# A change to a kernel

A Trainium2 kernel in Tile. Each change is traced through the code before it is run; then its result is given, and at the end why.

## The reference

~~~python
import jax, jax.numpy as jnp
from jax import lax
import numpy as np
D_MODEL = 1024
BATCH = 1
SEQ = 1024
DEPTH = 1
CHUNK = 64
Q_BLOCK = 128
MLA_HEADS = 8
QK_NOPE_DIM = 64
QK_ROPE_DIM = 32
V_HEAD_DIM = 64
Q_LORA_RANK = 384
KV_LORA_RANK = 256
MLA_WIDTH = MLA_HEADS * V_HEAD_DIM
ROPE_THETA = 10000.0
POOL_WINDOWS = (2, 4, 8, 16)
POOL_GROUPS = len(POOL_WINDOWS)
POOL_WIDTH = D_MODEL // 2
POOL_GROUP_DIM = POOL_WIDTH // POOL_GROUPS
N_BRANCHES = 2
EPS = 1e-6
IN_SIZES = (Q_LORA_RANK, KV_LORA_RANK, QK_ROPE_DIM, MLA_WIDTH, POOL_WIDTH, POOL_WIDTH, N_BRANCHES * D_MODEL)
IN_SPLITS = tuple(int(s) for s in np.cumsum(IN_SIZES)[:-1])
IN_TOTAL = int(sum(IN_SIZES))
kernel_name = "hybrid_mla_pool_gated_block"
def rms_norm(x, g):
    xf = x.astype(jnp.float32)
    y = xf * lax.rsqrt(jnp.mean(xf * xf, axis=-1, keepdims=True) + EPS)
    return (y * g.astype(jnp.float32)).astype(x.dtype)
def rope_tables(seq):
    half = QK_ROPE_DIM // 2
    inv_freq = ROPE_THETA ** (-jnp.arange(half, dtype=jnp.float32) / half)
    ang = jnp.arange(seq, dtype=jnp.float32)[:, None] * inv_freq[None, :]
    return jnp.cos(ang), jnp.sin(ang)
def apply_rope(x, cos, sin):
    xf = x.astype(jnp.float32)
    x1, x2 = jnp.split(xf, 2, axis=-1)
    out = jnp.concatenate([x1 * cos - x2 * sin, x1 * sin + x2 * cos], axis=-1)
    return out.astype(x.dtype)
def mla_attention(zq, zkv, zkr, q_norm, w_uq, kv_norm, w_ukv):
    b, s, _ = zq.shape
    cos, sin = rope_tables(s)
    c_q = rms_norm(zq, q_norm)
    q = jnp.einsum('bsr,rhd->bshd', c_q, w_uq)
    q_nope = q[..., :QK_NOPE_DIM]
    q_rope = apply_rope(q[..., QK_NOPE_DIM:], cos[None, :, None, :], sin[None, :, None, :])
    c_kv = rms_norm(zkv, kv_norm)
    kv = jnp.einsum('bsr,rhd->bshd', c_kv, w_ukv)
    k_nope = kv[..., :QK_NOPE_DIM]
    v = kv[..., QK_NOPE_DIM:]
    k_rope = apply_rope(zkr, cos[None], sin[None])
    scale = (QK_NOPE_DIM + QK_ROPE_DIM) ** -0.5
    key_chunk = jnp.arange(s) // CHUNK
    n_blocks = s // Q_BLOCK
    def one_block(i):
        start = i * Q_BLOCK
        qn = lax.dynamic_slice_in_dim(q_nope, start, Q_BLOCK, axis=1)
        qr = lax.dynamic_slice_in_dim(q_rope, start, Q_BLOCK, axis=1)
        sc = (jnp.einsum('bqhd,bkhd->bhqk', qn, k_nope).astype(jnp.float32)
              + jnp.einsum('bqhr,bkr->bhqk', qr, k_rope).astype(jnp.float32)) * scale
        q_chunk = (start + jnp.arange(Q_BLOCK)) // CHUNK
        mask = key_chunk[None, :] <= q_chunk[:, None]
        sc = jnp.where(mask[None, None], sc, -jnp.inf)
        p = jax.nn.softmax(sc, axis=-1).astype(v.dtype)
        return jnp.einsum('bhqk,bkhd->bqhd', p, v)
    o = lax.map(one_block, jnp.arange(n_blocks))
    o = jnp.transpose(o, (1, 0, 2, 3, 4)).reshape(b, s, MLA_WIDTH)
    return o
def multiscale_pool(u, pool_w, pool_scale):
    b, s, _ = u.shape
    uf = u.astype(jnp.float32)
    csum = jnp.cumsum(uf, axis=1)
    t = jnp.arange(s)
    outs = []
    for gi, w in enumerate(POOL_WINDOWS):
        sl = slice(gi * POOL_GROUP_DIM, (gi + 1) * POOL_GROUP_DIM)
        cg = csum[..., sl]
        shifted = jnp.pad(cg, ((0, 0), (w, 0), (0, 0)))[:, :s]
        count = jnp.minimum(t + 1, w).astype(jnp.float32)[None, :, None]
        d = (cg - shifted) / count - uf[..., sl]
        outs.append(jnp.einsum('bsc,cd->bsd', d, pool_w[gi].astype(jnp.float32)))
    y = jnp.concatenate(outs, axis=-1) * pool_scale.astype(jnp.float32)
    return y.astype(u.dtype)
def setup_inputs(seed: int = 0) -> dict:
    key = jax.random.key(seed)
    ks = jax.random.split(key, 14)
    f = jnp.float32
    def nrm(k, shape, fan_in):
        return jax.random.normal(k, shape, f) * (fan_in ** -0.5)
    return {
        "x": jax.random.normal(ks[0], (BATCH, SEQ, D_MODEL), f),
        "norm_in": 1.0 + 0.02 * jax.random.normal(ks[1], (D_MODEL,), f),
        "w_in": nrm(ks[2], (D_MODEL, IN_TOTAL), D_MODEL),
        "q_norm": 1.0 + 0.02 * jax.random.normal(ks[3], (Q_LORA_RANK,), f),
        "w_uq": nrm(ks[4], (Q_LORA_RANK, MLA_HEADS, QK_NOPE_DIM + QK_ROPE_DIM), Q_LORA_RANK),
        "kv_norm": 1.0 + 0.02 * jax.random.normal(ks[5], (KV_LORA_RANK,), f),
        "w_ukv": nrm(ks[6], (KV_LORA_RANK, MLA_HEADS, QK_NOPE_DIM + V_HEAD_DIM), KV_LORA_RANK),
        "pool_w": nrm(ks[7], (POOL_GROUPS, POOL_GROUP_DIM, POOL_GROUP_DIM), POOL_GROUP_DIM),
        "pool_scale": 1.0 + 0.02 * jax.random.normal(ks[8], (POOL_WIDTH,), f),
        "w_branch_attn": nrm(ks[9], (MLA_WIDTH, D_MODEL), MLA_WIDTH),
        "w_branch_pool": nrm(ks[10], (POOL_WIDTH, D_MODEL), POOL_WIDTH),
        "w_out": nrm(ks[11], (D_MODEL, D_MODEL), D_MODEL),
        "norm_final": 1.0 + 0.02 * jax.random.normal(ks[12], (D_MODEL,), f),
    }
def reference(x, norm_in, w_in, q_norm, w_uq, kv_norm, w_ukv, pool_w, pool_scale,
              w_branch_attn, w_branch_pool, w_out, norm_final):
    h = x
    for _ in range(DEPTH):
        hn = rms_norm(h, norm_in)
        z = jnp.einsum('bsd,de->bse', hn, w_in)
        zq, zkv, zkr, g_attn, u_pool, g_pool, g_merge = jnp.split(z, IN_SPLITS, axis=-1)
        y_attn = mla_attention(zq, zkv, zkr, q_norm, w_uq, kv_norm, w_ukv) * jax.nn.silu(g_attn)
        y_pool = multiscale_pool(u_pool, pool_w, pool_scale) * jax.nn.silu(g_pool)
        a = jnp.einsum('bsc,cd->bsd', y_attn, w_branch_attn)
        p = jnp.einsum('bsc,cd->bsd', y_pool, w_branch_pool)
        gate_a, gate_p = jnp.split(jax.nn.sigmoid(g_merge.astype(jnp.float32)).astype(h.dtype), 2, axis=-1)
        merged = gate_a * a + gate_p * p
        h = h + jnp.einsum('bsd,de->bse', merged, w_out)
    return rms_norm(h, norm_final)
_drawn_inputs = setup_inputs
def setup_inputs(seed=0):
    import zlib
    import numpy as np
    out = dict(_drawn_inputs(seed))
    spreads = {}
    factors = {'norm_in': 6.459, 'q_norm': 8.0, 'kv_norm': 8.0, 'pool_scale': 8.0, 'norm_final': 2.891}
    for name, (base, spread) in spreads.items():
        noise = np.random.default_rng([zlib.crc32(name.encode()), seed]).standard_normal(out[name].shape)
        drawn = base * np.exp(spread * noise) if base else spread * noise
        out[name] = __import__('jax').numpy.asarray(drawn.astype(out[name].dtype))
    for name, factor in factors.items():
        out[name] = (out[name] * factor).astype(out[name].dtype)
    return out
~~~

## The kernel

This version passes the check below. Parts that the changes do not touch are left out, as marked.

~~~python
from contextlib import ExitStack
import concourse.bass as bass
import concourse.tile as tile
from concourse import mybir
from concourse._compat import with_exitstack
from concourse.masks import make_identity
F32 = mybir.dt.float32
F32R = mybir.dt.float32r
AF = mybir.ActivationFunctionType
ALU = mybir.AluOpType
AX = mybir.AxisListType
P = 128
T = 1024
D = 1024
EPS = 1e-6
HEADS = 8
QK_DIM = 96
Q_RANK = 384
# ... lines 19 to 25 stand in the diff
        self.make, self.tag, self.real = make, tag, None
        self.writes, self.reads = [], []
        self.users = 0
        self.placed = None
    def get(self):
        if self.real is None:
            self.real = self.make()
        return self.real
class View:
    def __init__(self, buf, p0, p1, c0, c1, conv=()):
        self.buf, self.box, self.conv = buf, (p0, p1, c0, c1), conv
    def __getitem__(self, key):
        p0, p1, c0, c1 = self.box
        ps, cs = key
        a, b, _ = ps.indices(p1 - p0)
        c, d, _ = cs.indices(c1 - c0)
        return View(self.buf, p0 + a, p0 + b, c0 + c, c0 + d, self.conv)
# ... lines 43 to 45 left out
    def via(self, f):
        return View(self.buf, *self.box, self.conv + (f,))
    def f32(self):
        return self.via(lambda a: a.bitcast(F32))
# ... lines 50 to 55 left out
def real(x):
    return x.ap() if isinstance(x, View) else x
# ... lines 58 to 61 left out
class Plan:
    def __init__(self):
        self.ops = []
        self.bufs = {}
    def add(self, eng, emit, cost, reads, writes, nbytes=0):
        op = Op()
        op.eng, op.emit, op.cost, op.bytes = eng, emit, cost, nbytes
# ... lines 69 to 94 left out
    def order(self):
# ... lines 96 to 105 left out
        ready = {e: [] for e in engines}
        at = {e: 0.0 for e in engines}
# ... lines 108 to 115 left out
        while len(done) < total:
            best = None
            for e in engines:
# ... lines 119 to 132 left out
                if able:
                    first = min(a[0] for a in able)
# ... lines 135 to 171 left out
def hybrid_block_kernel(
# ... lines 173 to 182 left out
    w_p: bass.AP,
    w_ba: bass.AP,
    w_bp: bass.AP,
# ... lines 186 to 192 left out
):
# ... lines 194 to 197 left out
    pp = ctx.enter_context(tc.tile_pool(name="pp", bufs=1, space=bass.MemoryType.PSUM))
    plan = Plan()
    uid = [0]
    def buf(tag, cols, dt, name):
        uid[0] += 1
# ... lines 203 to 208 stand in the diff
        return View(b, 0, P, 0, cols)
    def dram(rows, name):
        b = Buf(lambda: tc.dram_tile([rows, T], F32, name=name), None)
        return View(b, 0, rows, 0, T)
    def t32(name):
        return buf("t", T, F32, name)
    def tr(name):
        return buf("t", T, F32R, name)
    def psum(v):
# ... lines 218 to 228 stand in the diff
            for o, a in seq:
                nc.tensor.transpose(real(o), real(a), real(ident))
        plan.add("PE", emit, 109.0 * len(seq), [m[1] for m in seq] + [ident], [m[0] for m in seq])
    def act(o, x, func, scale=1.0, bias=None, acc=None):
        def emit():
            kw = {} if bias is None else {"bias": real(bias)}
            if acc is not None:
                kw["accum_out"] = real(acc)
            nc.scalar.activation(real(o), real(x), func, scale=real(scale), **kw)
        c = 0.8333 * x.n + (52 if psum(x) else 94)
        c += 93 * len(views(scale, bias, acc))
        plan.add("ACT", emit, c, views(x, scale, bias), views(o, acc))
    def acopy(o, x):
        plan.add(
            "ACT",
            lambda: nc.scalar.copy(real(o), real(x)),
            0.8333 * x.n + (52 if psum(x) else 94),
            [x],
            [o],
# ... lines 248 to 254 stand in the diff
        if eng == "POOL":
            c = 1.0 * a.n + 90
        elif psum(a):
            c = 1.0417 * a.n + 68 + 62 * len(views(s1, s2))
        else:
            c = 0.521 * a.n + 68 + 62 * len(views(s1, s2))
        def emit():
            if op1 is None:
                e.tensor_scalar(real(o), real(a), real(s1), None, op0)
            else:
                e.tensor_scalar(real(o), real(a), real(s1), real(s2), op0, op1)
        plan.add(eng, emit, c, views(a, s1, s2), [o])
    def stt(o, a, s, b, op0, op1):
        c = 1.0417 * a.n + 68 + 62 * len(views(s))
        plan.add(
            "DVE",
            lambda: nc.vector.scalar_tensor_tensor(real(o), real(a), real(s), real(b), op0, op1),
            c,
            views(a, s, b),
            [o],
        )
# ... lines 276 to 278 left out
        plan.add("DVE", lambda: nc.vector.tensor_copy(real(o), real(a)), 0.521 * a.n + 68, [a], [o])
# ... lines 280 to 294 left out
    def dma(o, x):
        v = o if isinstance(o, View) else x
        p0, p1, c0, c1 = v.box
        plan.add(
            "SP",
            lambda: nc.sync.dma_start(real(o), real(x)),
            450,
            views(x),
            views(o),
            (p1 - p0) * (c1 - c0) * 4,
        )
    def split(h, l, x, eng="DVE"):
        acopy(h, x)
        tt(l, x, h.f32(), ALU.subtract, eng)
    def split_tile(x):
        h, l = tr("hi"), tr("lo")
        split(h, l, x)
        return h, l
    class Acc:
        def __init__(self, kind):
            if kind == "s":
                t = buf("s", T, F32, "ps")
                self.halves = [t[:, :512], t[:, 512:]]
                self.spans = [(t, 0, T)]
            else:
                self.halves = [buf(c, 512, F32, "pb") for c in kind]
                self.spans = [(t, 512 * i, 512 * i + 512) for i, t in enumerate(self.halves)]
    KINDS = ["s", "s", "pp", "of"]
    kind_at = [0]
    def next_acc():
# ... lines 325 to 337 stand in the diff
    memset(ones, 1.0)
    warm = const(1, F32, "warm")
    act(warm, ones, AF.Square)
    vec = const(17, F32, "vec")
    dma(vec, vecs)
    gin = [vec[:, k : k + 1] for k in range(8)]
    gq = [vec[:, 8 + k : 9 + k] for k in range(3)]
    gkv = [vec[:, 11 + k : 12 + k] for k in range(2)]
    pscale = [vec[:, 13 + k : 14 + k] for k in range(4)]
    plan.add("POOL", lambda: make_identity(nc, real(ident)), 500, [], [ident])
# ... lines 348 to 354 stand in the diff
    def cell(n=1):
        a = small_at[0]
        small_at[0] += n
        return small[:, a : a + n]
    ring = {}
    def cell_of(tag, n, i):
        if (tag, i % n) not in ring:
            ring[tag, i % n] = cell()
        return ring[tag, i % n]
    kr_d = [dram(32, f"kr_d{i}") for i in range(2)]
# ... lines 365 to 372 stand in the diff
            self.tag = raw_tag[0]
        def load(self):
            if self.src is None:
                return
            self.raw = buf(self.tag, 1024, F32, "wr")
            n = self.kt * self.width
            o = self.raw[:, :n]
            if self.kt > 1:
                o = o.via(lambda a: a.rearrange("p (k c) -> p k c", k=self.kt))
            dma(o, self.src)
        def split(self):
# ... lines 384 to 398 stand in the diff
            lo = t.via(lambda a: k3(a)[:, :, 32:64])
            acopy(hi, r)
            plan.ops[-1].cost = 310
            tt(lo, r, hi.f32(), ALU.subtract)
            plan.ops[-1].cost = 335
            self.h = [t[:, 64 * k : 64 * k + 64] for k in range(8)]
    items = []
    at = [0]
    def add(src, width, kt, run):
        items.append(Item(src, width, kt, run))
    def step(n=1):
        for _ in range(n):
            i = at[0]
            at[0] += 1
            if i + 1 < len(items):
                items[i + 1].split()
            if i + 2 < len(items):
                items[i + 2].load()
            items[i].run(items[i])
    xs = []
    sums = {}
    def add_square(key, sq):
        if key in sums:
            tt(sums[key], sums[key], sq, ALU.add, "POOL")
        else:
            sums[key] = sq
    pre = buf("f", 512, F32, "pre")
    for _ in range(WARM):
        mms([(pre, zero[:, :P], zero, True, True)])
        plan.ops[-1].cost = 427
    zq_acc = [Acc("s"), Acc("s"), Acc("pp")]
    def start_loads(k):
        w = t32("wq")
        x = t32("x")
        for a in range(0, T, 512 if k == 0 else T):
            b = a + (512 if k == 0 else T)
            dma(x[:, a:b], xT[k][:, a:b])
            if a == 0:
                dma(w[:, :Q_RANK], w_q[k])
        return w, x
# ... lines 439 to 474 stand in the diff
        dma(xt, xr[128 * i : 128 * i + 128, :])
        act(xt, xt, AF.Square, acc=v_tok[:, i : i + 1])
    for j in range(16):
        memset(icount[:, j : j + 1], 1.0 / (j + 1))
    cos, sin = t32("cos"), t32("sin")
    state = {}
    def evac_latent(acc, g, key):
        z, sq = t32("z"), t32("zsq")
        for ps, a, b in acc.spans:
            act(sq[:, a:b], ps, AF.Square)
            ts(z[:, a:b], ps, g, None, ALU.mult)
        add_square(key, sq)
        return z
    def col_sum(key):
        acc = next_acc()
        sq = sums.pop(key)
        mms([(acc.halves[0][:, c : c + 1], sq[:, 128 * c : 128 * c + 128], ones, True, True) for c in range(8)])
        plan.ops[-1].cost = 16 * 107
        return acc.halves[0][:, 0:8]
# ... lines 494 to 497 left out
        acc = next_acc()
# ... lines 499 to 517 left out
        for ps, a, b in facc.spans:
            tt(z[:, a:b], z[:, a:b], ps, ALU.mult)
        return split_tile(z)
    def run_zkv(j):
        def run(it):
            acc = Acc("of") if j == 0 else next_acc()
            if j == 0:
                for c in range(3):
                    zq.append(evac_latent(zq_acc[c], gq[c], "q"))
            prod(acc, it.h, it.l, xs)
            zkv.append(evac_latent(acc, gkv[j], "kv"))
            if j == 0:
                ts(v_tok, v_tok, 1.0 / D, EPS, ALU.mult, ALU.add)
                inv_sqrt(r_tok, v_tok)
            else:
                a = spread(r_tok)
                r = t32("rstd")
                for ps, c, d in a.spans:
                    acopy(r[:, c:d], ps)
                state["r"] = r
                norm_tok("q", QK_DIM / Q_RANK, QK_DIM * EPS)
        return run
    def run_kr(it):
        acc = next_acc()
# ... lines 542 to 548 stand in the diff
            )
        f = spread(f_tok["q"])
        norm_tok("kv", 1.0 / KV_RANK, EPS)
        state["cq"] = [latent(z, f) for z in zq]
        k1, k2 = t32("kr1"), t32("kr2")
        k1, k2 = k1[0:32, :], k2[0:32, :]
        for ps, a, b in acc.spans:
            acopy(k1[:, a:b], ps[32:64, :])
            tt(k1[:, a:b], ps[0:32, :], k1[:, a:b], ALU.add)
        tt(k1, k1, state["r"][0:32, :], ALU.mult)
        shuffle(k2, k1)
        tt(k1, k1, cos[0:32, :], ALU.mult, "POOL")
        tt(k2, k2, sin[0:32, :], ALU.mult)
        tt(k1, k1, k2, ALU.add)
        kh, kl = tr("krh"), tr("krl")
        split(kh[0:32, :], kl[0:32, :], k1)
        dma(kr_d[0], kh[0:32, :].f32())
        dma(kr_d[1], kl[0:32, :].f32())
    gates = []
    def scaled(acc):
        t = t32("g")
        for ps, a, b in acc.spans:
            tt(t[:, a:b], ps, state["r"][:, a:b], ALU.mult)
        return t
    def silu(t):
        s = t32("sig")
        act(s, t, AF.Sigmoid)
        tt(t, t, s, ALU.mult, "POOL")
        return t
    def run_gattn(j):
        def run(it):
            acc = next_acc()
            prod(acc, it.h, it.l, xs)
            if j == 0:
                f = spread(f_tok["kv"])
                state["ckv"] = [latent(z, f) for z in zkv]
            gates.append(silu(scaled(acc)))
        return run
    heads = []
    shared = {}
    def make_slots():
        heads.append({n: tr(n) for n in ("qh", "ql", "kh", "kl")})
    def dress_slots(d):
# ... lines 592 to 597 left out
        dma(d["kh"][64:96, :].f32(), kr_d[0])
        dma(d["kl"][64:96, :].f32(), kr_d[1])
    def load_rope(h):
        d = heads[h % 2]
        j = 32 * (h % 4)
        for x, n in enumerate("hl"):
            dma(d["q" + n][64:96, :].f32(), qr_d[h // 4][x][j : j + 32, :])
    def load_head(h):
# ... lines 606 to 608 left out
        for x, n in enumerate("hl"):
            dma(d["q" + n][0:64, :].f32(), qn_d[p][x][r : r + 64, :])
            dma(d["k" + n][0:64, :].f32(), kn_d[p][x][r : r + 64, :])
    def run_up(p, which, first):
        def run(it):
            acc = next_acc()
            cs = state["cq"] if which == "q" else state["ckv"]
            n = len(cs)
            if first:
# ... lines 618 to 624 stand in the diff
            dst = qn_d if which == "q" else kn_d
            if p == 0:
                if which == "q":
                    make_slots()
                dma(heads[0][which + "h"][0:64, :].f32(), h[0:64, :].f32())
                dma(heads[0][which + "l"][0:64, :].f32(), l[0:64, :].f32())
            r = 64 if p == 0 else 0
            dma(dst[p][0][r:P, :], h[r:P, :].f32())
            dma(dst[p][1][r:P, :], l[r:P, :].f32())
        return run
    def run_rope(t):
        def run(it):
            acc = next_acc()
# ... lines 638 to 644 stand in the diff
            shuffle(b, a)
            tt(a, a, cos, ALU.mult, "POOL")
            tt(b, b, sin, ALU.mult)
            tt(a, a, b, ALU.add)
            h, l = split_tile(a)
            dma(qr_d[t][0], h.f32())
            dma(qr_d[t][1], l.f32())
        return run
    vt = []
    def run_v(j):
        def run(it):
            if j == 0:
                shared["v"] = (it.h, it.l)
            wh, wl = shared["v"]
            c = "pofp"[j % 4]
            ps = buf(c, 512, F32, "pv")
            sl = slice(128 * j, 128 * j + 128)
            seq = []
            for k, (ch, cl) in enumerate(state["ckv"]):
                seq += [(ch[:, sl], wh[k]), (ch[:, sl], wl[k]), (cl[:, sl], wh[k])]
            mms([(ps, a, b, n == 0, n == 5) for n, (a, b) in enumerate(seq)])
            v = tr("v")
            v4 = lambda x: v.via(
                lambda a: a.rearrange("p (h x d) -> p h x d", h=HEADS, x=2)[:, :, x, :]
            )
            pv = ps.via(lambda a: a.rearrange("p (h d) -> p h d", h=HEADS))
            acopy(v4(0), pv)
            tt(v4(1), pv, v4(0).f32(), ALU.subtract)
            vt.append(v)
# ... lines 674 to 676 left out
    items.append(KrItem(w_kr, 32, 8, run_kr))
    for j in range(2):
        add(w_z[2 + j], 128, 8, run_gattn(j))
# ... lines 680 to 689 left out
    for j in range(2, 4):
        add(w_z[2 + j], 128, 8, run_gattn(j))
    n_pre = len(items)
    def run_gate(t):
        def run(it):
            for h in range(2):
                c = slice(512 * h, 512 * h + 512)
                ps = buf("f", 512, F32, "pf")
# ... lines 698 to 706 stand in the diff
                tt(g, ps, state["r"][:, c], ALU.mult)
                dma(gate_d[t][:, c], g)
        return run
# ... lines 710 to 722 stand in the diff
            prod(acc, it.h, it.l, xs)
# ... lines 724 to 739 stand in the diff
            while sh < w:
                nxt = t32("win")
                tt(nxt[:, sh:], cur[:, sh:], cur[:, : T - sh], ALU.add, "POOL")
                vcopy(nxt[:, :sh], cur[:, :sh])
# ... lines 744 to 796 stand in the diff
    raw_tag[0] = "t"
    for t in range(8):
        add(w_ba[t], 128, 4, run_branch_a(t))
# ... lines 800 to 817 stand in the diff
    items[0].split()
    items[1].load()
    step(n_pre)
    dress_slots(heads[0])
# ... lines 822 to 824 left out
    big = [t32("pr") for _ in range(5)]
    pr_of = {7: (0, 0), 6: (1, 0), 0: (1, 896), 5: (2, 0), 1: (2, 768), 4: (3, 0), 2: (3, 640), 3: (4, 0)}
    count = [0]
    for h in range(HEADS):
# ... lines 829 to 831 left out
        for qr in range(4):
            prs = []
            for i in (2 * qr, 2 * qr + 1):
                nk = 128 * (i + 1)
                ps = buf("s", T, F32, "sc")
                q = slice(128 * i, 128 * i + 128)
# ... lines 838 to 858 left out
            for g in range(qr + 1):
                ps = buf("p", 512, F32, "pt")
                seq, parts = [], []
# ... lines 862 to 870 left out
                pt = tr("pT")
                split(pt[:, :n], pt[:, 512 : 512 + n], ps[:, :n])
                mms(
# ... lines 874 to 885 left out
            a = buf("oa", 256, F32, "oa")
            r, c = (0, 64) if h % 2 == 0 else (64, 0)
            acopy(a[r : r + 64, :], o[c : c + 64, :256])
            tt(a[r : r + 64, :], o[r : r + 64, :256], a[r : r + 64, :], ALU.add)
            y = gates[h // 2][r : r + 64, 256 * qr : 256 * qr + 256]
# ... lines 891 to 897 stand in the diff
        sl = slice(128 * i, 128 * i + 128)
        res = t32("res")
        dma(res, xr[sl, :])
        last = i == 7
        cuts = [0, 512, 768, T] if last else [0, 512, T]
        tags = "pps" if last else "pp" if i % 2 else "of"
        ss, st = cell(3), cell()
        junk = t32("junk")
        spans = list(zip(cuts, cuts[1:]))
        for n, (a, b) in enumerate(spans):
            c = slice(a, b)
            ps = buf(tags[n], T if tags[n] == "s" else 512, F32, "po")[:, : b - a]
            for k in range(8):
                mh, ml = merged[k]
                wh, wl = wo[k]
                mms(
                    [
                        (ps, mh[:, sl], wh[:, c], k == 0, False),
                        (ps, mh[:, sl], wl[:, c], False, False),
                        (ps, ml[:, sl], wh[:, c], False, k == 7),
# ... lines 918 to 1003 left out
~~~

## The check

Each version is built for the chip and then run in the instruction-level simulator with its race detector on. The run must end, and the outputs must be finite and agree with the reference within bounds. A version can fail by a data race, a semaphore race, a deadlock, NaN or inf, wrong values, a read of memory that it has not written, or a refusal by the build. The simulator fills memory that was never written with NaN and refuses most reads of bytes that still belong to an earlier tile. Tile gives a tile its slot at its first write; tiles of one tag take their slots in the order in which the code first writes them, while other ready work may be reordered; a deadlock over slots is found when the kernel is built.

## Change 1, to the kernel above

~~~diff
--- before.py
+++ after.py
@@ -19,7 +19,7 @@
 KV_RANK = 256
 N_BG = 4
 WARM = 8
-SLOTS = {"t": 45, "wr": 1, "wh": 2, "wl": 2, "go": 2, "oa": 2, "s": 2, "p": 2, "o": 1, "f": 1}
+SLOTS = {"t": 45, "w": 5, "go": 2, "oa": 2, "s": 2, "p": 2, "o": 1, "f": 1}
 PSUM = "spof"
 class Buf:
     def __init__(self, make, tag):
@@ -203,6 +203,7 @@
         nm = f"{name}_{uid[0]}"
         pool = pp if tag in PSUM else tp
         b = Buf(lambda: pool.tile([P, cols], dt, tag=tag, bufs=SLOTS[tag], name=nm), tag)
+        b.nm = name
         return View(b, 0, P, 0, cols)
     def const(cols, dt, name):
         b = Buf(lambda: cp.tile([P, cols], dt, name=name), None)
@@ -218,11 +219,12 @@
         return isinstance(v, View) and v.buf.tag is not None and v.buf.tag in PSUM
     def views(*xs):
         return [x for x in xs if isinstance(x, View)]
-    def mms(seq):
+    def mms(seq, onto=False):
         def emit():
+            kw = {"skip_group_check": True} if onto else {}
             for o, a, b, s, e in seq:
-                nc.tensor.matmul(real(o), real(a), real(b), start=s, stop=e)
-        cost = sum(max(107.0, 2.5 + b.n / 2.4) for _, _, b, _, _ in seq)
+                nc.tensor.matmul(real(o), real(a), real(b), start=s, stop=e, **kw)
+        cost = sum(max(60.0, 13.0 + b.n / 2.4) for _, _, b, _, _ in seq)
         plan.add("PE", emit, cost, [x for m in seq for x in m[1:3]], [m[0] for m in seq])
     def transposes(seq):
         def emit():
@@ -248,7 +250,7 @@
         )
     def tt(o, a, b, op, eng="DVE"):
         e = nc.vector if eng == "DVE" else nc.gpsimd
-        c = 1.0417 * a.n + 68 if eng == "DVE" else 2.105 * a.n + 150
+        c = 1.2 * a.n + 70 if eng == "DVE" else 2.7 * a.n + 150
         plan.add(eng, lambda: e.tensor_tensor(real(o), real(a), real(b), op), c, [a, b], [o])
     def ts(o, a, s1, s2, op0, op1=None, eng="DVE"):
         e = nc.vector if eng == "DVE" else nc.gpsimd
@@ -325,13 +327,15 @@
         k = KINDS[kind_at[0] % 4]
         kind_at[0] += 1
         return Acc(k)
-    def prod(acc, wh, wl, xs):
-        n = len(xs)
-        for k, (xh, xl) in enumerate(xs):
+    def halves(hl):
+        return [tuple((v[:, :512], v[:, 512:]) for v in pair) for pair in hl]
+    def prod(acc, wh, wl, mov):
+        n = len(mov)
+        for k, (xh, xl) in enumerate(mov):
             seq = []
             for a, b, f, l in ((wh, xh, k == 0, False), (wh, xl, False, False), (wl, xh, False, k == n - 1)):
                 for h in range(2):
-                    seq.append((acc.halves[h], a[k], b[:, 512 * h : 512 * h + 512], f, l))
+                    seq.append((acc.halves[h], a[k], b[h], f, l))
             mms(seq)
     ident = const(P, F32, "ident")
     ones = const(1, F32, "ones")
@@ -348,7 +352,7 @@
     icount = const(16, F32, "icount")
     eps = const(1, F32, "eps")
     memset(eps, EPS)
-    zero = buf("wl", 1024, F32R, "zero")[:, :512]
+    zero = buf("w", 1024, F32R, "zero")[:, :512]
     plan.add("DVE", lambda: nc.vector.memset(real(zero.f32()), 0.0), 300, [], [zero])
     small = const(256, F32, "small")
     small_at = [0]
@@ -365,8 +369,12 @@
     qr_d = [[dram(P, f"qr_d{t}{i}") for i in range(2)] for t in range(2)]
     qn_d = [[dram(P, f"qn_d{p}{i}") for i in range(2)] for p in range(4)]
     kn_d = [[dram(P, f"kn_d{p}{i}") for i in range(2)] for p in range(4)]
-    gate_d = [dram(P, f"gate_d{t}") for t in range(N_BG)]
-    raw_tag = ["wr"]
+    gate_d = [dram(P, f"gate_d{t}") for t in range(16)]
+    gp_d = [dram(P, f"gp_d{t}") for t in range(4)]
+    d_d = [dram(P, f"d_d{t}") for t in range(4)]
+    y_d = [dram(P, f"y_d{t}") for t in range(4)]
+    ma_d = [dram(P, f"ma_d{t}") for t in range(8)]
+    raw_tag = ["w"]
     class Item:
         def __init__(self, src, width, kt, run):
             self.src, self.width, self.run, self.kt = src, width, run, kt
@@ -384,15 +392,15 @@
             if self.src is None:
                 return
             n = self.kt * self.width
-            h = buf("wh", 1024, F32R, "wh")[:, :n]
-            l = buf("wl", 1024, F32R, "wl")[:, :n]
+            h = buf("w", 1024, F32R, "wh")[:, :n]
+            l = buf("w", 1024, F32R, "wl")[:, :n]
             split(h, l, self.raw[:, :n])
             w = self.width
             self.h = [h[:, k * w : k * w + w] for k in range(self.kt)]
             self.l = [l[:, k * w : k * w + w] for k in range(self.kt)]
     class KrItem(Item):
         def split(self):
-            t = buf("wh", 1024, F32R, "wh")[:, :512]
+            t = buf("w", 1024, F32R, "wh")[:, :512]
             k3 = lambda a: a.rearrange("p (k c) -> p k c", k=8)
             r = self.raw[:, :256].via(k3)
             hi = t.via(lambda a: k3(a)[:, :, 0:32])
@@ -439,36 +447,31 @@
     raws = [start_loads(k) for k in range(3)]
     for k in range(8):
         w, x = raws[k]
-        wh, wl = buf("wh", 1024, F32R, "wqh"), buf("wl", 1024, F32R, "wql")
-        h, l = tr("xh"), tr("xl")
-        step_n = 512 if k == 0 else T
+        wh, wl = buf("w", 1024, F32R, "wqh"), buf("w", 1024, F32R, "wql")
+        xa, xb = tr("xa"), tr("xb")
+        if k < 4:
+            xs.append(((xa[:, :512], xb[:, :512]), (xa[:, 512:], xb[:, 512:])))
+            step_n = 512
+        else:
+            xs.append(((xa[:, :512], xa[:, 512:]), (xb[:, :512], xb[:, 512:])))
+            step_n = T
         for a in range(0, T, step_n):
             c = slice(a, a + step_n)
-            act(h[:, c], x[:, c], AF.Copy, scale=gin[k])
+            h, l = (xs[k][0][a // 512], xs[k][1][a // 512]) if k < 4 else (xa, xb)
+            act(h, x[:, c], AF.Copy, scale=gin[k])
             if a == 0:
                 if k == 0:
                     vcopy(wh[:, :Q_RANK], w[:, :Q_RANK])
                     tt(wl[:, :Q_RANK], w[:, :Q_RANK], wh[:, :Q_RANK].f32(), ALU.subtract)
                 else:
                     split(wh[:, :Q_RANK], wl[:, :Q_RANK], w[:, :Q_RANK])
-            stt(l[:, c], x[:, c], gin[k], h[:, c].f32(), ALU.mult, ALU.subtract)
-        xs.append((h, l))
+            stt(l, x[:, c], gin[k], h.f32(), ALU.mult, ALU.subtract)
         if k + 3 < 8:
             raws.append(start_loads(k + 3))
+        h, l = xs[k]
         for a, b, f, e in ((wh, h, k == 0, False), (wh, l, False, False), (wl, h, False, k == 7)):
             for hf in range(2):
-                mms(
-                    [
-                        (
-                            zq_acc[c].halves[hf],
-                            a[:, 128 * c : 128 * c + 128],
-                            b[:, 512 * hf : 512 * hf + 512],
-                            f,
-                            e,
-                        )
-                        for c in range(3)
-                    ]
-                )
+                mms([(zq_acc[c].halves[hf], a[:, 128 * c : 128 * c + 128], b[hf], f, e) for c in range(3)])
     v_tok, r_tok = cell(8), cell(8)
     for i in range(8):
         xt = t32("xt")
@@ -542,7 +545,7 @@
         for k, (xh, xl) in enumerate(xs):
             mms(
                 [
-                    (acc.halves[h][:64, :], it.h[k], b[:, 512 * h : 512 * h + 512], k == 0 and j == 0, k == 7 and j == 1)
+                    (acc.halves[h][:64, :], it.h[k], b[h], k == 0 and j == 0, k == 7 and j == 1)
                     for j, b in enumerate((xh, xl))
                     for h in range(2)
                 ]
@@ -618,7 +621,7 @@
                 shared[which] = (it.h, it.l)
             wh, wl = shared[which]
             o = n * (p if which == "k" else p % 2)
-            prod(acc, wh[o : o + n], wl[o : o + n], cs)
+            prod(acc, wh[o : o + n], wl[o : o + n], halves(cs))
             h, l = tr("uh"), tr("ul")
             for ps, a, b in acc.spans:
                 split(h[:, a:b], l[:, a:b], ps)
@@ -638,7 +641,7 @@
             if t == 0:
                 shared["r"] = (it.h, it.l)
             wh, wl = shared["r"]
-            prod(acc, wh[3 * t : 3 * t + 3], wl[3 * t : 3 * t + 3], state["cq"])
+            prod(acc, wh[3 * t : 3 * t + 3], wl[3 * t : 3 * t + 3], halves(state["cq"]))
             a, b = t32("ra"), t32("rb")
             for ps, c, d in acc.spans:
                 acopy(a[:, c:d], ps)
@@ -698,9 +701,9 @@
                 for k, (xh, xl) in enumerate(xs):
                     mms(
                         [
-                            (ps, it.h[k], xh[:, c], k == 0, False),
-                            (ps, it.h[k], xl[:, c], False, False),
-                            (ps, it.l[k], xh[:, c], False, k == 7),
+                            (ps, it.h[k], xh[h], k == 0, False),
+                            (ps, it.h[k], xl[h], False, False),
+                            (ps, it.l[k], xh[h], False, k == 7),
                         ]
                     )
                 g = buf("go", 512, F32, "go")
@@ -710,13 +713,139 @@
     for t in range(N_BG):
         add(w_z[14 + t], 128, 8, run_gate(t))
     ys = []
-    ds = [None] * 4
-    gpool = [None] * 4
     yp = [None] * 4
-    m_a = [None] * 8
     merged = [None] * 8
     wo = [None] * 8
     gl = {}
+    B = {
+        "b11": [(xs[k][0][0], xs[k][1][0]) for k in range(4)],
+        "b21": [(xs[4 + k][0][0], xs[4 + k][1][0]) for k in range(4)],
+        "b22": [(xs[4 + k][0][1], xs[4 + k][1][1]) for k in range(4)],
+    }
+    lft, rgt = slice(0, 512), slice(512, T)
+    x_again = {}
+    def load_x(k):
+        a, b = t32("xa"), t32("xb")
+        dma(a, xT[k])
+        dma(b, xT[4 + k])
+        x_again[k] = (a, b)
+    def put(name, v):
+        t = tr(name)
+        h, l = t[:, :512], t[:, 512:]
+        split(h, l, v)
+        B.setdefault(name, []).append((h, l))
+    def block_sums(k):
+        a, b = x_again.pop(k)
+        tt(a[:, lft], a[:, rgt], a[:, lft], ALU.subtract)
+        ts(a[:, lft], a[:, lft], gin[k], None, ALU.mult)
+        act(a[:, rgt], a[:, rgt], AF.Copy, scale=gin[k])
+        put("t1", a[:, lft])
+        stt(a[:, rgt], b[:, rgt], gin[4 + k], a[:, rgt], ALU.mult, ALU.subtract)
+        stt(b[:, rgt], b[:, rgt], gin[4 + k], a[:, lft], ALU.mult, ALU.subtract)
+        put("t2", b[:, rgt])
+        put("t3", a[:, rgt])
+        stt(b[:, lft], b[:, lft], gin[4 + k], b[:, rgt], ALU.mult, ALU.subtract)
+        put("t4", b[:, lft])
+    class Pair(Item):
+        ORDER = (("A11", "b11"), ("S1", "t1"), ("S2", "t2"), ("A12", "b21"), ("S3", "t3"), ("S4", "b22"), ("A22", "t4"))
+        def __init__(self, i, posts, eng):
+            self.i, self.posts, self.eng = i, posts, eng
+            self.src = w_z[i]
+        def load(self):
+            self.q = {}
+            for e in range(2):
+                raw = t32("wr")
+                dma(raw.via(lambda a: a.rearrange("p (k c) -> p k c", k=8)), w_z[self.i + e])
+                self.q[f"A{e + 1}1"], self.q[f"A{e + 1}2"] = raw[:, lft], raw[:, rgt]
+        def operand(self, name):
+            j = len(self.ops)
+            t = buf("tw"[j % 2], T, F32R, "wp")
+            split(t[:, lft], t[:, rgt], self.q[name])
+            self.ops[name] = [(t[:, 128 * k : 128 * k + 128], t[:, 512 + 128 * k : 640 + 128 * k]) for k in range(4)]
+        def both(self, name, a, b, op, home):
+            o = self.q[home]
+            tt(o, self.q[a], self.q[b], op)
+            self.q[name] = o
+        def preps(self):
+            self.ops = {}
+            S, A = ALU.subtract, ALU.add
+            return [
+                lambda: (self.operand("A11"), self.operand("A22")),
+                lambda: (self.both("S1", "A21", "A22", A, "A22"), self.operand("S1")),
+                lambda: self.both("S3", "A11", "A21", S, "A21"),
+                lambda: (self.both("S2", "S1", "A11", S, "A11"), self.operand("S2")),
+                lambda: self.operand("A12"),
+                lambda: self.operand("S3"),
+                lambda: (self.both("S4", "A12", "S2", S, "A12"), self.operand("S4")),
+            ]
+        def product(self, bank, which, first):
+            a, b = self.ORDER[which]
+            for k, ((ah, al), (bh, bl)) in enumerate(zip(self.ops[a], B[b])):
+                mms(
+                    [
+                        (bank, ah, bh, first and k == 0, False),
+                        (bank, ah, bl, False, False),
+                        (bank, al, bh, False, k == 3),
+                    ],
+                    onto=not first,
+                )
+        def run(self, it, tick):
+            s = buf("s", T, F32, "ps")
+            a, c = s[:, lft], s[:, rgt]
+            r = state["r"]
+            o1, o2 = t32("z"), t32("z")
+            c11, c12, c21, c22 = o1[:, lft], o1[:, rgt], o2[:, lft], o2[:, rgt]
+            self.product(a, 0, True)
+            acopy(c21, a)
+            tick()
+            self.product(c, 1, True)
+            tt(c22, c, c21, ALU.add)
+            tick()
+            b = buf("p", 512, F32, "pb")
+            self.product(b, 2, True)
+            tt(c12, b, c21, ALU.add)
+            tick()
+            self.product(a, 3, False)
+            tt(c11, a, r[:, lft], ALU.mult)
+            tick()
+            self.product(b, 4, False)
+            tt(c22, b, c22, ALU.add)
+            tt(c22, c22, r[:, rgt], ALU.mult, self.eng)
+            tick()
+            self.product(c, 5, False)
+            tt(c12, c, c12, ALU.add)
+            tt(c12, c12, r[:, rgt], ALU.mult, self.eng)
+            self.posts[0](o1)
+            tick()
+            self.product(b, 6, False)
+            tt(c21, b, c21, ALU.add)
+            tt(c21, c21, r[:, lft], ALU.mult, self.eng)
+            self.posts[1](o2)
+            tick()
+    loaded, ready = [0], [0]
+    def step_on(n):
+        for _ in range(n):
+            i = at[0]
+            at[0] += 1
+            it = items[i]
+            pair = isinstance(it, Pair)
+            while loaded[0] < min(i + 3, len(items)):
+                items[loaded[0]].load()
+                loaded[0] += 1
+            todo = []
+            while ready[0] < min(i + 2, len(items)):
+                nxt = items[ready[0]]
+                ready[0] += 1
+                todo += nxt.preps() if isinstance(nxt, Pair) else [nxt.split]
+            tick = lambda: todo and todo.pop(0)()
+            if pair:
+                it.run(it, tick)
+                while todo:
+                    tick()
+            else:
+                while todo:
+                    tick()
+                it.run(it)
     def run_direct(t):
         def run(it):
             acc = next_acc()
@@ -724,16 +853,34 @@
             gl[t] = scaled(acc)
             act(gl[t], gl[t], AF.Sigmoid)
         return run
-    def run_u(g):
+    def run_branch_a(t):
         def run(it):
+            if t < N_BG:
+                gl[t] = t32("gate")
+                dma(gl[t], gate_d[t])
+                act(gl[t], gl[t], AF.Sigmoid)
             acc = next_acc()
-            prod(acc, it.h, it.l, xs)
-            if g == 0:
-                raw, h, l = t32("pw"), tr("pwh"), tr("pwl")
-                dma(raw[:, :512].via(lambda a: a.rearrange("p (k c) -> p k c", k=4)), w_p)
-                split(h[:, :512], l[:, :512], raw[:, :512])
-                shared["pw"] = (h, l)
-            u = scaled(acc)
+            prod(acc, it.h, it.l, halves(ys))
+            g = gl.pop(t)
+            for ps, a, b in acc.spans:
+                tt(g[:, a:b], ps, g[:, a:b], ALU.mult)
+            dma(ma_d[t], g)
+            if t % 2 == 0:
+                load_x(t // 2)
+            else:
+                block_sums(t // 2)
+        return run
+    def spill_silu(dst):
+        def f(o):
+            dma(dst, silu(o))
+        return f
+    def spill_sigmoid(dst):
+        def f(o):
+            act(o, o, AF.Sigmoid)
+            dma(dst, o)
+        return f
+    def windows(g):
+        def f(u):
             w = 2 << g
             cur = u
             sh = 1
@@ -744,53 +891,61 @@
                 cur = nxt
                 sh *= 2
             tt(cur[:, : w - 1], cur[:, : w - 1], icount[:, : w - 1], ALU.mult)
-            d = t32("d")
-            tt(d[:, : w - 1], cur[:, : w - 1], u[:, : w - 1], ALU.subtract)
-            stt(d[:, w - 1 :], cur[:, w - 1 :], 1.0 / w, u[:, w - 1 :], ALU.mult, ALU.subtract)
-            ds[g] = split_tile(d)
-        return run
-    def run_gpool(g):
-        def run(it):
+            tt(cur[:, : w - 1], cur[:, : w - 1], u[:, : w - 1], ALU.subtract)
+            stt(cur[:, w - 1 :], cur[:, w - 1 :], 1.0 / w, u[:, w - 1 :], ALU.mult, ALU.subtract)
+            dma(d_d[g], cur)
+        return f
+    class PoolItem(Item):
+        def __init__(self, g):
+            super().__init__(w_p if g == 0 else None, 128, 4, self.go)
+            self.g = g
+        def load(self):
+            super().load()
+            self.d, self.y = t32("d"), t32("gp")
+            dma(self.d, d_d[self.g])
+            dma(self.y, gp_d[self.g])
+        def split(self):
+            super().split()
+            if self.g == 0:
+                shared["pw"] = (self.h, self.l)
+            self.ds = split_tile(self.d)
+        def go(self, it):
+            g = self.g
             acc = next_acc()
-            prod(acc, it.h, it.l, xs)
-            gpool[g] = silu(scaled(acc))
-        return run
-    def run_pw(g):
-        def run(it):
-            acc = next_acc()
-            ph, pl = (v[:, 128 * g : 128 * g + 128] for v in shared["pw"])
-            prod(acc, [ph], [pl], [ds[g]])
-            y = gpool[g]
+            ph, pl = (v[g] for v in shared["pw"])
+            prod(acc, [ph], [pl], halves([self.ds]))
             for ps, a, b in acc.spans:
-                stt(y[:, a:b], ps, pscale[g], y[:, a:b], ALU.mult, ALU.mult)
-            yp[g] = split_tile(y)
-        return run
-    def run_branch_a(t):
-        def run(it):
-            if t < N_BG:
-                gl[t] = t32("gate")
-                dma(gl[t], gate_d[t])
-                act(gl[t], gl[t], AF.Sigmoid)
-            acc = next_acc()
-            prod(acc, it.h, it.l, ys)
-            g = gl.pop(t)
-            for ps, a, b in acc.spans:
-                tt(g[:, a:b], ps, g[:, a:b], ALU.mult)
-            m_a[t] = g
-        return run
-    def run_branch_p(t):
-        def run(it):
+                stt(self.y[:, a:b], ps, pscale[g], self.y[:, a:b], ALU.mult, ALU.mult)
+            dma(y_d[g], self.y)
+    class BranchItem(Item):
+        def __init__(self, t):
+            super().__init__(w_bp[t], 128, 4, self.go)
+            self.t = t
+        def load(self):
+            super().load()
+            if self.t == 0:
+                for g in range(4):
+                    yp[g] = t32("y")
+                    dma(yp[g], y_d[g])
+            self.g, self.m = t32("gate"), t32("ma")
+            dma(self.g, gate_d[8 + self.t])
+            dma(self.m, ma_d[self.t])
+        def split(self):
+            super().split()
+            if self.t == 0:
+                for g in range(4):
+                    yp[g] = split_tile(yp[g])
+        def go(self, it):
+            t, g = self.t, self.g
             raw = t32("wo")
             dma(raw, w_o[t])
             acc = next_acc()
-            prod(acc, it.h, it.l, yp)
+            prod(acc, it.h, it.l, halves(yp))
             wo[t] = split_tile(raw)
-            g = gl.pop(8 + t)
             for ps, a, b in acc.spans:
                 tt(g[:, a:b], ps, g[:, a:b], ALU.mult)
-            tt(g, g, m_a[t], ALU.add, "DVE" if t == 7 else "POOL")
+            tt(g, g, self.m, ALU.add, "DVE" if t == 7 else "POOL")
             merged[t] = split_tile(g)
-        return run
     direct = list(range(N_BG, 8))
     for t in direct[:2]:
         add(w_z[14 + t], 128, 8, run_direct(t))
@@ -800,18 +955,17 @@
         if t % 2 == 1 and len(direct) > 2 + t // 2:
             u = direct[2 + t // 2]
             add(w_z[14 + u], 128, 8, run_direct(u))
-    for g in range(4):
-        add(w_z[6 + g], 128, 8, run_u(g))
-    for g in range(4):
-        add(w_z[10 + g], 128, 8, run_gpool(g))
-        if g:
-            add(None, 0, 0, run_pw(g - 1))
-    for t in range(8, 16):
-        add(w_z[14 + t], 128, 8, run_direct(t))
-        if t == 8:
-            add(None, 0, 0, run_pw(3))
+    for g in (0, 2):
+        items.append(Pair(10 + g, (spill_silu(gp_d[g]), spill_silu(gp_d[g + 1])), "POOL"))
+    for g in (0, 2):
+        items.append(Pair(6 + g, (windows(g), windows(g + 1)), "DVE"))
+    for t in (8, 10, 12, 14):
+        items.append(Pair(14 + t, (spill_sigmoid(gate_d[t]), spill_sigmoid(gate_d[t + 1])), "POOL"))
+        if t in (10, 12):
+            for g in (t - 10, t - 9):
+                items.append(PoolItem(g))
     for t in range(8):
-        add(w_bp[t], 128, 4, run_branch_p(t))
+        items.append(BranchItem(t))
     items[0].load()
     dma(cos, cos_t)
     dma(sin, sin_t)
@@ -891,7 +1045,8 @@
             tt(y, a[r : r + 64, :], y, ALU.mult, "POOL")
     for g in gates:
         ys.append(split_tile(g))
-    step(len(items) - n_pre)
+    loaded[0], ready[0] = n_pre + 2, n_pre + 1
+    step_on(len(items) - n_pre)
     nf = t32("nf")
     dma(nf, nfin)
     for i in range(8):
~~~

### Trace

1. Hunks in order.
- `SLOTS`: `wr` 1, `wh` 2, `wl` 2 become `w` 5; `t` stays 45.
- `buf`: a name attribute is added.
- `mms`: flag `onto`, giving `skip_group_check`, and new costs. `tt`: new costs.
- `prod`, kr, up, rope and gate products: moving operands arrive as half pairs.
- `zero`, `Item`, `KrItem` and the first loop: tag `w`; x is stored as `xa`/`xb`.
- DRAM: `gate_d` has 16 tiles; `gp_d`, `d_d`, `y_d` and `ma_d` are new.
- New `load_x`, `block_sums`, `Pair`, `step_on`.
- `run_branch_a` spills; new `windows`, `PoolItem`, `BranchItem`; a new item list.
- Tail: `loaded`/`ready` are set and `step_on` replaces `step`.

2. Space. The w-family slots hold 1024 four-byte columns, 4 KiB each. Before: 45+1+2+2 = 50 slots. After: 45+5 = 50. SBUF does not grow.

3. Does the x layout match its readers? For k<4, `xs[k][0]` is (xa left, xb left), the high parts of both token halves, and `xs[k][1]` is (xa right, xb right), the low parts. The writes take `xs[k][0][a // 512]` with a = 0 and 512, each 512 wide, matching `x[:, c]`. For k=4..7, xa is all high and xb all low, each written T wide. `prod` reads `b[h]`, and `halves` converts cq, ckv, ys, yp and ds. Every printed caller fits.

4. Algebra. `block_sums`: a left = B12-B11 = T1. a right becomes B22-B12 = T3. b right becomes B22-T1 = T2. b left becomes B21-T2, which is -T4. Weights: S1=A21+A22, S3=A11-A21, S2=S1-A11, S4=A12-S2. Each overwritten home was either split into an operand already or is not read again. In `run`, bank a holds P1 and then P1+P2, which is C11. c22 = (S1·T1+P1) + (S2·T2+S3·T3). c12 = S2·T2+P1 + (S1·T1+S4·B22). c21 = P1+S2·T2+S3·T3-A22·T4. All four agree with the block product.

5. Accumulating again after a read. `first and k == 0` is False for products 3 to 6, so the bits set by the first product remain. The Trainium skill's PSUM page says a matmul without `first_mm` adds where the bit is set, and allows a synchronised read in mid-group. Banks a and c are the separate 2 KiB halves of an `s` tile and b is a `p` tile, so no second start clears either. The intended group check is skipped by `onto`.

6. Can tag `w` run out? Operands with odd j are A22, S2 and S3: three per pair. Before ba7 runs: its h,l 2 + 3 = 5. Between pairs the old ones die in turn: 4. Pair 24 with Pool0's split: 3+2 = 5. `shared["pw"]` stays through Pool3 while Pair 28 is prepared: 2+3 = 5. Pair 28 with Branch0: 3+2 = 5. In the earlier stepping the live set is at most the old 1+2+2. On entry to `step_on`, lines 674-676 and 680-689 are left out, so the exact `n_pre` there is unseen. The first loads come before a split, but a blocked `l` waits only for the current product, which does not need it. No cycle shows.

7. Can tag `t` run out? At ba7: xs 12, r 1, ys 8, sums 12, x again 2, gate 1, raws 4, operands up to 4, giving 44; the second raw is dead by S4. At Pool3: xs 12, r 1, sums 16 = 29; Pool3 has y and ds 3; Pair 28 raws 2; Branch0 has raw 1, y 4, gate and ma 2; 41 in all. With A11, S1 and A12 it is 44, and at S4 the second raw is dead. During Pair 28, the 43 at the start lose A11 and the four b11 tiles after product 0, which leaves room for o2 and the yp splits. All fit in 45.

8. Who writes each DRAM tile before its first read? The last items are Pair 22, Pair 24, Pool0, Pool1, Pair 26, Pool2, Pool3, Pair 28, Branch0 to Branch7.
- `gp_d` and `d_d`: written by the pairs at 10, 12, 6 and 8. Pool0 loads during the step of Pair 22, later than all four. Closed.
- `ma_d`: written by the eight branch_a items, before the pairs. Closed.
- `gate_d[8]`: written by Pair 22, read at Pool3's step. `gate_d[9]` is read at Pair 28's step. `gate_d[14]` and `[15]` are written by Pair 28 and read by Branch6 and Branch7 loads, at the steps of Branch4 and Branch5. Closed.

9. `y_d` remains. The writer is `dma(y_d[g], self.y)` in `PoolItem.go`. The reader is `dma(yp[g], y_d[g])` for g=0..3 in `BranchItem.load` at t == 0. When does Branch0 load? `while loaded[0] < min(i + 3, len(items))` loads item i+2 at the top of the step. Let Pool3 be item i. Then Pair 28 is i+1 and Branch0 is i+2. At the previous step (Pool2) the bound was Pair 28, so Branch0 was not loaded yet. At Pool3's step Branch0.load is emitted first, then Pair 28's preps through `while todo: tick()`, and only then `it.run(it)`, which is Pool3's `go`.

10. So y_d[0], y_d[1] and y_d[2] were written in earlier steps, but y_d[3] is read before its only write is added. Could reordering save it? Dependencies follow code order: the read comes first, so the later write can only be a write-after-read. `y_d[3]` is a fresh DRAM tile from `dram(P, f"y_d{t}")` with no other writer in the diff. The read is of memory never written, on every schedule. Its contents would go through `split_tile(yp[g])` into every branch product, as NaN.

11. Other new accesses. The POOL multiplies in `run` touch only SBUF (`c22`, `c12`, `c21`, `r`), and the PSUM reads are on ACT or DVE. `windows` writes `cur`, which is never `u`, since even w=2 makes one `nxt`. `super().load()` with src None returns at once. No fault here.

12. Weighing. The block algebra, accumulation and both slot tags hold. The certain fault is Branch0 prefetching `y_d[3]` two items ahead, before Pool3 has stored it. The forecast is a failure by reading never-written DRAM; NaN would be its consequence if the read itself were let through.

Verdict before the run: it reads memory that it has not written, or goes out of bounds (chance of passing: 4 in 100).

### Result

The version produced NaN or inf.

~~~text
NonfiniteError: y_d3_5033 has 131072 nan elements, 100%
~~~

## Trying a fix

Steps 9 and 10 hold: `y_d3_5033` is `y_d[3]`, and its 131072 NaN elements, 100%, are all 128 x 1024 of it. Branch0's load is emitted before Pool3's store. The repair must put that read after the store; Branch0's `split`, run in Pair 28's step, does.

~~~diff
--- before.py
+++ after.py
@@ -924,8 +924,4 @@
         def load(self):
             super().load()
-            if self.t == 0:
-                for g in range(4):
-                    yp[g] = t32("y")
-                    dma(yp[g], y_d[g])
             self.g, self.m = t32("gate"), t32("ma")
             dma(self.g, gate_d[8 + self.t])
@@ -935,5 +931,7 @@
             if self.t == 0:
                 for g in range(4):
-                    yp[g] = split_tile(yp[g])
+                    y = t32("y")
+                    dma(y, y_d[g])
+                    yp[g] = split_tile(y)
         def go(self, it):
             t, g = self.t, self.g
~~~

All four `y_d` stores now precede their reads in code order. The other spilled tiles already do. Tag `t` holds about 40 tiles when Pair 28 starts; product 0 frees five, and the eight split tiles with one transient `y` reach about 43 of 45. No new cycle over slots shows. What remains is a numerical or ordering fault that the NaN hid, above all in the block products. Chance of passing: 88 in 100.

The patched version passed the check.

The pass confirms the forecast's order of stores and reads, finds no deadlock over slots in this build, and bears out the block products within the check's bounds; it was not run on a chip. The slot counts themselves were not measured. The patch cures the fault and keeps the spilling. It gives up one item of prefetch for the four `y_d` tiles. The other spilled tiles need no such move.

## Why change 1 failed

The deciding rule is one of program order: a scratch tile must be stored in program order before its load, since a load emitted first leaves only a write-after-read dependency, and no wait can then supply the data. How `Plan.add` and `Plan.order` keep that order stands largely in left-out lines; the message and the patched run agree with it. The NaN fill is the check's. Before the change `run_pw` kept its result in SBUF with `yp[g] = split_tile(y)`, so no DRAM tile lay between writer and reader. A chip would be harmed too: the DMA would fetch whatever the scratch DRAM held, and it feeds every `BranchItem` product (not run).

The trace in hindsight. The forecast was right as to cause. The run reported the read as NaN in that tile, which step 12 gave as the consequence "if the read itself were let through"; that doubt is now settled. Steps 9 and 10 decided it. Step 6 left the entry to `step_on` partly to left-out lines. Both builds reached simulation, so no slot deadlock was found, as steps 6 and 7 expected. The first run did not settle the algebra of step 4; the patched version passed the comparison with the reference, which bears it out within the bounds.

To carry over. When a scratch DRAM tile is spilled by one work item and prefetched by a later one, compare the prefetch distance with the item list: the load for item i+2 is emitted before item i runs, so its data must be stored by item i-1 or earlier.
